# A change to a kernel

A Trainium2 kernel in raw Bass. Each change is traced through the code before it is run; then its result is given, and at the end why.

## The inputs

From the reference program:

~~~python
D_MODEL = 1024
BATCH = 1
SEQ = 256
DEPTH = 1
CHUNK = 64
Q_BLOCK = 128
ATT_HEADS = 8
ATT_HEAD_DIM = 64
ATT_WIDTH = ATT_HEADS * ATT_HEAD_DIM
IDX_HEADS = 8
IDX_DIM = 64
TOPK_MAX = 256
REL_BUCKETS = 32
REL_MAX_DIST = 1024
CONV_CH = 512
CONV_WIDTH = 31
N_BRANCH = 2
PEER_HEADS = 8
N_KEYS = 128
N_EXPERTS = N_KEYS * N_KEYS
PEER_QDIM = 256
PEER_HALF = PEER_QDIM // 2
PEER_TOPK = 16
PEER_TOKEN_BLOCK = 128
PLE_DIM = 256
EPS = 1e-6
IN_WIDTHS = (ATT_WIDTH, ATT_WIDTH, ATT_WIDTH, IDX_HEADS * IDX_DIM, IDX_DIM, IDX_HEADS, 2 * CONV_CH, N_BRANCH * D_MODEL)
IN_TOTAL = 3 * ATT_WIDTH + IDX_HEADS * IDX_DIM + IDX_DIM + IDX_HEADS + 2 * CONV_CH + N_BRANCH * D_MODEL
CTX_LEN = 256
GRID_W = 64
D_MIX = D_MODEL
D_CONV = D_MIX // 2
D_RWKV = D_MIX - D_CONV
RWKV_HEAD = 64
RWKV_HEADS = D_RWKV // RWKV_HEAD
W_LORA = 64
A_LORA = 64
G_LORA = 128
N_DIR = 2
D_FF = ((8 * D_MODEL // 3 + 127) // 128) * 128
PROJ = 3 * D_CONV + 3 * D_RWKV + W_LORA + A_LORA + G_LORA
def setup_inputs(seed=0):
    out = dict(first_inputs(seed))
    for name, value in second_inputs(seed + 1).items():
        if name != "x":
            out[name + "_2"] = value
    return out
def setup_inputs(seed=0):
    import zlib
    import numpy as np
    out = dict(_drawn_inputs(seed))
    spreads = {}
    factors = {'rel_bias': 3.026,
     'b_gate': 5.868,
     'q_norm_g': 3.935,
     'k_norm_g': 4.287,
     'conv_ln_b': 3.869,
     'ple_norm_g': 6.212,
     'ctx_2': 8.0,
     'c_ctx_2': 8.0,
     'ada_b_2': 4.541,
     'rw_w0_2': 3.631,
     'rw_w_up_2': 8.0,
     'rw_a0_2': 2.868,
     'rw_k_k_2': 24.172,
     'rw_k_a_2': 8.0,
     'rw_ln_g_2': 5.931,
     'rw_ln_b_2': 64.0,
     'ffn_conv_b_2': 40.77,
     'norm2_g_2': 3.113}
    for name, (base, spread) in spreads.items():
        noise = np.random.default_rng([zlib.crc32(name.encode()), seed]).standard_normal(out[name].shape)
        drawn = base * np.exp(spread * noise) if base else spread * noise
        out[name] = __import__('jax').numpy.asarray(drawn.astype(out[name].dtype))
    for name, factor in factors.items():
        out[name] = (out[name] * factor).astype(out[name].dtype)
    return out
~~~

## The kernel

This version passes the check below. Parts that the changes do not touch are left out, as marked.

~~~python
from contextlib import ExitStack
import math
import numpy as np
import concourse.bass as bass
from concourse import mybir
F32 = mybir.dt.float32
U32 = mybir.dt.uint32
ALU = mybir.AluOpType
ACT = mybir.ActivationFunctionType
AX_X = mybir.AxisListType.X
P = 128
T = 256
TB = T // P
D = 1024
DC = D // P
AH = 8
# ... lines 17 to 19 left out
CC = CONV_CH // P
TOPK = 64
IDX_SCALE = (64 ** -0.5) * (8 ** -0.5)
REL_BUCKETS, REL_MAX = 32, 1024
PH, NK, PK = 8, 128, 16
NSEL = PH * PK
QUARTERS = 4
HEADS = PH // QUARTERS
# ... lines 28 to 36 left out
DECAY_SCALE = math.exp(-0.5)
# ... lines 38 to 41 left out
RING = 8
GROUP = 2
QUADS, QP = 4, 32
ADA_SLOTS = 4
WSLOTS = 2
# ... lines 47 to 100 left out
    half = REL_BUCKETS // 2
# ... lines 102 to 150 left out
def build(nc, dram, out_dram):
# ... lines 152 to 157 left out
    with ExitStack() as ctx:
        sems = {}
        def S(name):
            if name not in sems:
                sems[name] = ctx.enter_context(nc.semaphore(name))
            return sems[name]
# ... lines 164 to 182 left out
        xres = sb("xres", [P, TB, D])
        actT = sb("actT", [P, DC, T])
# ... lines 185 to 191 left out
        def K(name, p=P):
            at, n = KC[name]
            return const[0:p, at:at + n]
        def C(name, i=0, n=1):
            at = SC[name][0] + i
            return small[:, at:at + n]
        PS = whole(ctx.enter_context(nc.psum_tensor("psum", [P, 8, 512], F32)), [P, 8, 512])
        G = [PS[:, 2 * i:2 * i + 2, :].rearrange("p i n -> p (i n)") for i in range(2)]
        AUX = PS[:, 4:8, :]
# ... lines 201 to 213 left out
        ycv = chunks(CC)
# ... lines 215 to 219 left out
        mixT = chunks(DC)
        toep = r.take(AH * T).rearrange("p (s t) -> p s t", s=AH)
# ... lines 222 to 251 left out
        diag = r.take(RING * QP).rearrange("p (g n) -> p g n", g=RING)
# ... lines 253 to 261 left out
        qpT = chunks(16)
# ... lines 263 to 265 left out
        keysT = r.take(2 * PH * NK).rearrange("p (g n) -> p g n", g=2 * PH)
        gbc = r.take(D)
        r = rest
        sc = [r.take(2 * PH * NK).rearrange("p (g n) -> p g n", g=2 * PH) for _ in range(TB)]
# ... lines 270 to 289 left out
        def scan_memory(full, r, free, beside=None):
# ... lines 291 to 377 left out
        UPPER_HALF = ("att_out0", "att_out1")
# ... lines 379 to 385 left out
        def home(i):
            name, width, parts = tiles[i]
            n, first = parts[0][1] * width, upper_half(name)
# ... lines 389 to 393 left out
        for i, (name, _, parts) in enumerate(tiles):
# ... lines 395 to 397 left out
        def sp_weights(sp):
            for i, (name, width, parts) in enumerate(tiles):
# ... lines 400 to 410 left out
                former = ring_at.get(name, 0) - (2 * WSLOTS if name in UPPER_HALF else WSLOTS)
                if former >= 0:
                    sp.wait_ge(S("tile_done"), tile_at[in_ring[former]] + 1)
# ... lines 414 to 418 left out
        def pe_tile(pe, name, buffer=True):
            i = tile_at[name]
            _, width, parts = tiles[i]
            pe.wait_ge(landed(i), landed_at[i])
            if buffer and i >= 2:
                pe.wait_ge(S(f"freed{i % 2}"), i // 2)
            return home(i), G[i % 2]
        def pe_features(pe, name, act, n_chunks=4):
            w, out = pe_tile(pe, name)
            kc = w.shape[1]
            for c in range(n_chunks):
                for k in range(kc):
                    mm = nc.tensor.matmul(out[:, c * T:(c + 1) * T], w[:, k, c * P:(c + 1) * P], act[:, k, :],
                                          start=(k == 0), stop=(k == kc - 1))
            mm.then_inc(S("tile_done"), 1)
        def pe_tokens(pe, name, act):
            w, out = pe_tile(pe, name)
            kc = w.shape[1]
            for b in range(TB):
                for k in range(kc):
                    mm = nc.tensor.matmul(out[:, b * 512:(b + 1) * 512], act[:, k, b * P:(b + 1) * P], w[:, k, :],
                                          start=(k == 0), stop=(k == kc - 1))
# ... lines 441 to 447 stand in the diff
            eng.wait_ge(S("half_done"), HALF_TILES.index(name) + 1)
            return G[tile_at[name] % 2]
        def product(eng, name, chunks=4):
            i = tile_at[name]
            eng.wait_ge(S("tile_done"), i + 1)
            return G[i % 2]
        def freed(name):
            return S(f"freed{tile_at[name] % 2}")
        def feat(ps, n=4):
            return ps[:, 0:n * T].rearrange("p (c t) -> p c t", c=n)
        def toks(ps):
            return ps[:, :].rearrange("p (b n) -> p b n", b=TB)
        ACT_LOADS = ("lora", "ctx", "pT", "gup", "fg")
        def act_load(act, name, dst, src):
            if ACT_LOADS.index(name):
                act.wait_ge(S("act_load"), 16 * ACT_LOADS.index(name))
# ... lines 464 to 469 left out
        def act_norm(act, tag, src, dst, col, ready=(), gain=False):
# ... lines 471 to 476 left out
            nc.scalar.activation(stat[:, col + 2:col + 4], stat[:, col:col + 2], ACT.Sqrt, scale=1.0 / D,
                                 bias=K("eps")).then_inc(S("norm_root"), 1)
            if not gain:
                act.wait_ge(S("norm_recip"), so_far(tag, 1, 1))
                nc.scalar.activation(dst[:, 0, :], src[:, 0, :], ACT.Copy,
                                     scale=stat[:, col + 4:col + 5]).then_inc(S("normed_ok"), 1)
        def dve_norm(dve, steps, tag, src, dst, col, gain=None, ready=()):
# ... lines 484 to 513 left out
        def copy_turned(eng, tag, banks, gain, shift, dst, odd, which=None):
            for i in range(odd, DC // 2, 2) if which is None else which:
                eng.wait_ge(S("turn_pe"), so_far(tag, DC // 2, i + 1))
                for c in (2 * i, 2 * i + 1):
# ... lines 518 to 524 left out
                    else:
                        ins = nc.scalar.activation(dst[:, c, :], ps, ACT.Identity, scale=g,
                                                   bias=shift(c) if shift else 0.0)
                ins.then_inc(S("turn_dve" if odd else "turn_act"), 1)
        def turned(eng, tag):
            eng.wait_ge(S("turn_act"), so_far(tag, 2, 2))
            eng.wait_ge(S("turn_dve"), so_far(tag, 2, 2))
        aux = [AUX[:, i, :] for i in range(4)]
        ROOT_COLS = dict(n1=0, n2=8, n3=16, n4=32, n5=40, n6=48)
        ROOT_STEPS = dict(act=dict(n1=("s00", "root0", "root1"),
                                   n2=("s00", "s10", "e", "s01", "root0", "root1"),
                                   n3=("s00", "s10", "e", "root0", "root1"),
                                   n4=("s00", "s10", "e", "s01", "root0", "root1"),
# ... lines 538 to 544 stand in the diff
                                   n6=("rec0", "out0", "s11", "rec1", "out1_0", "out1_1")))
        def norm_at(who, tag, step):
            tags = list(ROOT_COLS)
            return sum(len(ROOT_STEPS[who][x]) for x in tags[:tags.index(tag)]) + ROOT_STEPS[who][tag].index(step) + 1
        def square_sum(tag, b, i):
            at = ROOT_COLS[tag] + b + 2 * i
            return stat[:, at:at + 1]
        def root_of(tag, b):
            at = ROOT_COLS[tag] + 6 + b
            return stat[:, at:at + 1]
        def halves_of(a, b, i=None):
            return a[:, b, :] if i is None else a[:, b, 512 * i:512 * (i + 1)]
# ... lines 557 to 563 left out
        def act_first_half(act, tag):
            act.wait_ge(S("norm_act"), norm_at("act", tag, "s10"))
            at = ROOT_COLS[tag]
            nc.scalar.activation(stat[:, at + 4:at + 6], stat[:, at:at + 2], ACT.Identity, scale=1.0 / D,
                                 bias=K("eps")).then_inc(S("norm_act"), 1)
        def act_root(act, tag, b, whole_sum=False):
            if whole_sum:
                if b:
                    act.wait_ge(S("norm_dve"), norm_at("dve", tag, "s10"))
                else:
                    act.wait_ge(S("norm_act"), norm_at("act", tag, "s00"))
                bias = K("eps")
            else:
                if b:
                    act.wait_ge(S("norm_dve"), norm_at("dve", tag, "s11"))
                    act.wait_ge(S("norm_act"), norm_at("act", tag, "e"))
                else:
                    act.wait_ge(S("norm_act"), norm_at("act", tag, "s01"))
                bias = stat[:, ROOT_COLS[tag] + 4 + b:ROOT_COLS[tag] + 5 + b]
            nc.scalar.activation(root_of(tag, b), square_sum(tag, b, 0 if whole_sum else 1), ACT.Sqrt, scale=1.0 / D,
                                 bias=bias).then_inc(S("norm_act"), 1)
        FUNCTIONS = ("n3", "ple", "n4", "n6", "gelu", "n1", "n2")
        def act_function(tag, func):
            at = 56 + FUNCTIONS.index(tag)
            nc.scalar.activation(stat[:, at:at + 1], K("eps"), func)
        def dve_squares(dve, tag, junk, i=1):
            src = halves_of(xres, 1, i)
            nc.vector.tensor_tensor_reduce(junk, src, src, 1.0, 0.0, ALU.mult, ALU.add,
                                           square_sum(tag, 1, i or 0)).then_inc(S("norm_dve"), 1)
        def dve_reciprocal(dve, tag, b):
# ... lines 594 to 599 stand in the diff
                nc.vector.tensor_scalar(norm_diag[:, b, :], K("ident"), root_of(tag, b), None, ALU.mult).then_inc(
                    S("norm_dve"), 1)
        CHUNK_LEAD = 2
# ... lines 603 to 609 stand in the diff
                    for b in range(TB):
                        if c == 0:
                            pe.wait_ge(S("norm_dve"), norm_at("dve", tag, f"diag{b}"))
                        mm = nc.tensor.matmul(chunk_bank(c)[:, b * P:(b + 1) * P], xres[:, b, c * P:(c + 1) * P],
                                              norm_diag[:, b, :], start=True, stop=True)
                    mm.then_inc(S("chunk_pe"), 1)
                k = c - CHUNK_LEAD
                if k < 0:
                    continue
                if k == 0:
                    w, out = pe_tile(pe, name)
                pe.wait_ge(S("chunk_dve" if k % 2 else "chunk_act"), chunks_before(tag) // 2 + k // 2 + 1)
                for i in range(TB):
                    if tokens:
                        mm = nc.tensor.matmul(out[:, i * 512:(i + 1) * 512], actT[:, k, i * P:(i + 1) * P], w[:, k, :],
                                              start=(k == 0), stop=(k == DC - 1))
                    else:
                        mm = nc.tensor.matmul(out[:, 2 * i * T:(2 * i + 1) * T], w[:, k, 2 * i * P:(2 * i + 1) * P],
                                              actT[:, k, :], start=(k == 0), stop=(k == DC - 1))
            if not tokens:
                for i in range(2):
                    for k in range(DC):
                        mm = nc.tensor.matmul(out[:, (2 * i + 1) * T:(2 * i + 2) * T],
                                              w[:, k, (2 * i + 1) * P:(2 * i + 2) * P], actT[:, k, :],
                                              start=(k == 0), stop=(k == DC - 1))
            mm.then_inc(S("tile_done"), 1)
        def copy_chunks(eng, tag, gain, shift, odd):
            for c in range(odd, DC, 2):
                eng.wait_ge(S("chunk_pe"), chunks_before(tag) + c + 1)
                ps = chunk_bank(c)
                if odd:
                    if shift:
                        ins = nc.vector.tensor_scalar(actT[:, c, :], ps, gain(c), shift(c), ALU.mult, ALU.add)
                    else:
                        ins = nc.vector.tensor_scalar(actT[:, c, :], ps, gain(c), None, ALU.mult)
                else:
                    ins = nc.scalar.activation(actT[:, c, :], ps, ACT.Identity, scale=gain(c),
                                               bias=shift(c) if shift else 0.0)
                ins.then_inc(S("chunk_dve" if odd else "chunk_act"), 1)
# ... lines 649 to 652 left out
        def pe_project(pe):
            pe.wait_ge(S("const_in"), 16)
            pe.wait_ge(S("rel_in"), 32)
            nc.tensor.matmul(AUX[0:AH, 0, 0:3 * P], relb, onehot, start=True, stop=True).then_inc(S("rel_pe"), 1)
            pe.wait_ge(S("rel_cp"), 1)
            pe_norm_tile(pe, "n1", "glu_g")
            pe.wait_ge(S("const_rest"), 16)
            pe_features(pe, "glu_a", actT)
# ... lines 661 to 667 stand in the diff
            pe_features(pe, "qi", actT)
            w, out = pe_tile(pe, "kiwi")
            for b in range(TB):
                for k in range(DC):
                    mm = nc.tensor.matmul(out[:, 512 * b:512 * b + P + AH], actT[:, k, b * P:(b + 1) * P], w[:, k, 0:P + AH],
                                          start=(k == 0), stop=(k == DC - 1))
# ... lines 674 to 680 stand in the diff
                    mm = nc.tensor.transpose(AUX[:, 2 * (g // 2) + at // 512, at % 512:at % 512 + P],
                                             qk[:, g, c * P:(c + 1) * P], K("ident"))
            mm.then_inc(S("qk_t"), 1)
            wait_freed(pe, "kiwi")
            for b in range(TB):
                mm = nc.tensor.transpose(G[tile_at["kiwi"] % 2][:, b * P:(b + 1) * P], ki_tok[:, b, :], K("ident"))
            mm.then_inc(S("qk_t"), 1)
            gate0 = pe_features_by_chunk(pe, "gate0", actT)
            next(gate0)
# ... lines 690 to 758 left out
        def pe_mix(pe):
            pe.wait_ge(S("av_cp"), TB)
            for i in range(2):
                pe_features(pe, f"att_out{i}", attT)
            w, out = pe_tile(pe, "mix_out0")
            for half in range(2):
                pe.wait_ge(S("mix_ok"), 2 * half + 2)
                for b in range(TB):
                    for k in range(4 * half, 4 * half + 4):
# ... lines 768 to 774 stand in the diff
            act.wait_ge(S("x_in"), 16)
            act_squares(act, "n1", 0, junk=junk_0)
            act.wait_ge(S("rel_pe"), 1)
            nc.scalar.copy(hbias, AUX[0:AH, 0, 0:3 * P]).then_inc(S("rel_cp"), 1)
            act_root(act, "n1", 0, whole_sum=True)
            act_root(act, "n1", 1, whole_sum=True)
            act.wait_ge(S("small_in"), 16)
            copy_chunks(act, "n1", lambda c: C("attn_g", c), None, 0)
            act.wait_ge(S("c_in"), 16)
# ... lines 784 to 791 stand in the diff
            act.wait_ge(freed("q"), tile_at["q"] // 2 + 1)
            nc.scalar.activation(qksq, qk, ACT.Square).then_inc(S("qk_sq"), 1)
            nc.scalar.copy(vtok, toks(product(act, "v"))).then_inc(freed("v"), 1)
            act.wait_ge(S("qk_ss"), 1)
            nc.scalar.activation(qks, qks, ACT.Sqrt, scale=1.0 / HD, bias=K("eps")).then_inc(S("qk_rt"), 1)
            nc.scalar.copy(qiT, feat(product(act, "qi"))).then_inc(freed("qi"), 1)
            out = product(act, "kiwi")
            nc.scalar.copy(ki_tok, toks(out)[:, :, 0:P])
            nc.scalar.copy(wi, toks(out)[:, :, P:P + AH]).then_inc(freed("kiwi"), 1)
            act.wait_ge(freed("kiwi"), tile_at["kiwi"] // 2 + 1)
            act.wait_ge(freed("qi"), tile_at["qi"] // 2 + 1)
            act.wait_ge(S("qk_t"), 1)
            nc.scalar.activation(qT, AUX[:, 0:2, :].rearrange("p i (c t) -> p (i c) t", t=T), ACT.Copy,
                                 scale=C("q_g")).then_inc(S("qT_cp"), 1)
            act.wait_ge(S("qk_t"), 2)
            nc.scalar.copy(kiT, G[tile_at["kiwi"] % 2][:, 0:T]).then_inc(S("qi_cp"), 2)
# ... lines 808 to 813 left out
            def gates_of(i):
                ps = feat(product(act, f"gate{i}"))
                for c in range(4):
                    ins = nc.scalar.activation(gates[:, 4 * i + c, :], ps[:, c, :], ACT.Sigmoid,
                                               bias=C("b_gate", 4 * i + c))
                ins.then_inc(freed(f"gate{i}"), 1)
# ... lines 820 to 822 left out
            nc.scalar.activation(lnr, AUX[:, 1, 0:T], ACT.Sqrt, bias=K("eps")).then_inc(S("cv_rt"), 1)
            act.wait_ge(S("cv_dve"), 3)
            for c in range(CC):
                nc.scalar.activation(cvT[:, c, :], ycv[:, c, :], ACT.Silu, scale=C("conv_ln_g", c),
                                     bias=C("conv_ln_b", c)).then_inc(S("cvT_ok"), 1)
            for b in range(TB):
# ... lines 829 to 834 left out
                nc.scalar.copy(prT[:, 0:m, :], AUX[:, 0:m // 4, :].rearrange("p i (h t) -> p (i h) t", t=P)).then_inc(
                    S("pt_cp"), 1)
                act.wait_ge(S("av_pe"), b + 1)
                nc.scalar.copy(attT[:, :, b * P:(b + 1) * P],
                               AUX[:, 0, :].rearrange("p (c t) -> p c t", c=4)).then_inc(S("av_cp"), 1)
        def dve_first(dve, st):
# ... lines 841 to 849 left out
            def some(n):
                for _ in range(n):
                    next(mod, None)
# ... lines 853 to 906 left out
            st.link(nc.vector.tensor_tensor(ycv, ycv, AUX[:, 0:1, 0:T].to_broadcast([P, CC, T]), ALU.subtract))
            nc.vector.tensor_tensor(ysq, ycv, ycv, ALU.mult).then_inc(S("cv_dve"), 1)
            some(8)
            dve.wait_ge(S("cv_rt"), 1)
            st.link(nc.vector.reciprocal(lnr, lnr))
            nc.vector.tensor_tensor(ycv, ycv, lnr.unsqueeze(1).to_broadcast([P, CC, T]), ALU.mult).then_inc(S("cv_dve"), 1)
            for b in range(TB):
                n = P * (b + 1)
                if b:
# ... lines 916 to 922 stand in the diff
                st.link(nc.vector.scalar_tensor_tensor(logit[:, :, 0:n], aux_slots(n), HD ** -0.5, bias8[:, :, 0:n],
                                                       ALU.mult, ALU.add))
                st.link(nc.vector.tensor_reduce(smax, logit[:, :, 0:n], AX_X, ALU.max))
                nc.vector.tensor_tensor(logit[:, :, 0:n], logit[:, :, 0:n], bc(smax, P, AH, n),
                                        ALU.subtract).then_inc(S("lg_sub"), 1)
# ... lines 928 to 934 left out
            for i in range(2):
                if i:
                    some(3)
                dve.wait_ge(freed("gate2"), tile_at["gate2"] // 2 + 1)
                dve.wait_ge(freed("gate3"), tile_at["gate3"] // 2 + 1)
                nc.vector.tensor_tensor(mixT[:, 4 * i:4 * i + 4, :], feat(product(dve, f"conv_out{i}")),
                                        gates[:, DC + 4 * i:DC + 4 * i + 4, :], ALU.mult).then_inc(
                                            freed(f"conv_out{i}"), 1)
            for i in range(2):
                some(3)
                nc.vector.tensor_tensor(ysq, feat(product(dve, f"att_out{i}")), gates[:, 4 * i:4 * i + 4, :],
                                        ALU.mult).then_inc(freed(f"att_out{i}"), 1)
                dve.wait_ge(freed(f"att_out{i}"), tile_at[f"att_out{i}"] // 2 + 1)
                nc.vector.tensor_tensor(mixT[:, 4 * i:4 * i + 4, :], mixT[:, 4 * i:4 * i + 4, :], ysq,
# ... lines 949 to 955 stand in the diff
            dst = xres[:, :, 0:512]
            nc.vector.tensor_tensor(dst, toks(product(dve, f"{name}0")), dst, ALU.add).then_inc(freed(f"{name}0"), 1)
            between()
            for b in range(TB):
                dst = halves_of(xres, b, 1)
                nc.vector.tensor_tensor(dst, toks(half_product(dve, f"{name}1", b))[:, b, :], dst, ALU.add).then_inc(
                    freed(f"{name}1") if b else S("norm_dve"), 1)
        def wait_freed(eng, name):
            eng.wait_ge(freed(name), tile_at[name] // 2 + 1)
        CONST_HEAD = KC["flip"][0]
        def sp_start(sp):
            sp.dma_start(xres, dram["x"].rearrange("(b p) d -> p b d", p=P)).then_inc(S("x_in"), 16)
            sp.dma_start(const[:, 0:CONST_HEAD], dram["const"][:, 0:CONST_HEAD]).then_inc(S("const_in"), 16)
            sp.dma_start(small[:, :], dram["small"]).then_inc(S("small_in"), 16)
        def pool_first(pool):
            pool.dma_start(relb, dram["rel_bias"]).then_inc(S("rel_in"), 16)
            pool.dma_start(onehot, dram["onehot"]).then_inc(S("rel_in"), 16)
            pool.wait_ge(S("rel_cp"), 1)
# ... lines 974 to 977 left out
            pool.dma_start(keysT, dram["keysT"]).then_inc(S("keys_in"), 16)
            pool.dma_start(gbc, dram["ffn_norm_g"].partition_broadcast(P)).then_inc(S("keys_in"), 16)
            pool.wait_ge(S("chunk_pe"), DC)
            pool.dma_start(silu_c.rearrange("p n k -> p (n k)"), dram["cc"].partition_broadcast(P)).then_inc(S("c_in"), 16)
            pool_modulation(pool, range(2 * DC), adaw)
        def pool_modulation(pool, which, slots):
            for j in which:
                if j >= ADA_SLOTS:
                    pool.wait_ge(S("ada_used"), j - ADA_SLOTS + 1)
# ... lines 987 to 992 left out
        def dve_modulation(dve, st):
            dve.wait_ge(S("silu_c"), 1)
            for j in range(2 * DC):
                slot = j % ADA_SLOTS
                dve.wait_ge(S(f"ada_in{slot}"), 16 * (j // ADA_SLOTS + 1))
                for n in range(2):
                    rest = (1.0, 0.0, ALU.mult, ALU.add, modT[:, j, n:n + 1])
                    w, c = adaw[:, slot, :], silu_c[:, n, :]
                    if n:
                        nc.vector.tensor_tensor_reduce(w, w, c, *rest).then_inc(S("ada_used"), 1)
# ... lines 1003 to 1007 left out
        def dve_late_modulation(dve, st):
            dve.wait_ge(S("silu_c"), 2)
            for j in range(2 * DC, 6 * DC):
# ... lines 1011 to 1013 left out
                nc.vector.tensor_tensor_reduce(w, w, late_c, 1.0, 0.0, ALU.mult, ALU.add,
                                               modT[:, j, 0:1]).then_inc(S("ada_used"), 1)
                yield
            dve.wait_ge(S("ada_used"), 6 * DC)
            dve_scales(dve, st, slice(2 * DC, 6 * DC), 1, ("x2",))
            yield
        def dve_scales(dve, st, part, n, norms):
            dst = modT[:, part, 0:n]
            bias = C("ada_b", part.start, part.stop - part.start)
            st.link(nc.vector.tensor_tensor(dst, dst, bc(bias, P, part.stop - part.start, n), ALU.add))
            for norm in norms:
                g, first, n, gain = NORMS[norm]
# ... lines 1026 to 1031 left out
        PER_TURN = RING // GROUP
        TURNS = NSEL // RING
        GROUPS = PER_TURN * TURNS
        SUMS = AUX[:, 0:2, :]
        SUM_READS = 3
        assert TURNS * RING == NSEL and RING % QUADS == 0 and GROUP * 2 == QUADS
        def rows_ahead(b, t, g):
            return t * RING + (NSEL * b + g * GROUP)
        def turn_slots(b, t, first=0, count=RING):
            for k in range(first, first + count):
                n = NSEL * b + k
# ... lines 1043 to 1048 stand in the diff
        FIRST = {what: AUX[:, i, 0:HEADS * PK] for i, what in enumerate("eg")}
        def pe_spread(pe, what, turn, dst):
            pe.wait_ge(S(f"spread_{what}_in"), turn + 1)
            if turn:
                pe.wait_ge(S("sc_cp"), QUARTERS * TB)
            if turn:
                pe.wait_ge(S("eidx_ok" if what == "e" else "gates_done"), turn)
            src = spread_e if what == "e" else spread_g
            n = HEADS * PK
            for j in range(QUADS):
                mm = nc.tensor.matmul(dst[QP * j:QP * (j + 1), :], K("ident_q"), src[:, n * j:n * (j + 1)],
                                      start=True, stop=True)
            mm.then_inc(S(f"spread_{what}"), 1)
# ... lines 1062 to 1071 left out
        def sp_last_tokens(sp):
            sp.wait_ge(S("normed_out"), 16)
# ... lines 1074 to 1088 left out
        def act_quads(act):
            product(act, "ctx_v")
            for g in range(QUADS):
                act.wait_ge(S("quads_pe"), QUADS * (QUADS if g == QUADS - 1 else g + 1))
                nc.scalar.copy(quad_row(1, g), G[g % 2]).then_inc(S("quads_cp"), 1)
                yield
        def act_quad_tokens(act, half):
            for j in range(QUADS):
                src = normed_rows[0:P].rearrange("(g t) d -> t g d", g=QUADS)
# ... lines 1098 to 1122 stand in the diff
            for c in range(4):
                for k in range(kc):
                    mm = nc.tensor.matmul(out[:, c * T:(c + 1) * T], w[:, k, c * P:(c + 1) * P], act[:, k, :],
                                          start=(k == 0), stop=(k == kc - 1))
                if c == 3:
# ... lines 1128 to 1138 stand in the diff
            for b in range(TB):
                act_squares(act, "n2", b, 0)
            act_first_half(act, "n2")
# ... lines 1142 to 1181 stand in the diff
            act.wait_ge(S("gate_sub"), QUARTERS * b + quarter + 1)
# ... lines 1183 to 1195 stand in the diff
            for _ in mod:
                pass
            dve.wait_ge(S("ada_used"), 2 * DC)
            st.settle()
# ... lines 1200 to 1205 stand in the diff
            n_s = 2 * n_h
            scores = sc[b][:, 2 * heads[0]:2 * heads[-1] + 2, :]
            turn = QUARTERS * b + quarter
            dve.wait_ge(S("sc_cp"), TB * quarter + b + 1)
            for g in range(n_s):
# ... lines 1211 to 1295 left out
        def pool_rows(pool):
            for n in range(TB * NSEL):
# ... lines 1298 to 1300 left out
                if n >= RING:
                    former = divmod(n - RING, NSEL)
# ... lines 1303 to 1321 left out
        def act_group(act, b, t, g, count):
# ... lines 1323 to 1327 left out
            for j in range(count):
                nc.scalar.activation(acts[:, g, j:j + 1], gelu[:, g, j:j + 1], ACT.Copy,
                                     scale=gate[:, b, bass.ds(t * RING + (g * GROUP + j), 1)]).then_inc(S("acts_ok"), 1)
            for k, pos, n, filled in turn_slots(b, t, g * GROUP, count):
                j = k - g * GROUP
                act.wait_ge(S("acts_ok"), rows_ahead(b, t, g) + j + 1)
                nc.scalar.activation(diag[:, pos, :], K("ident_q"), ACT.Copy,
                                     scale=acts[:, g, j:j + 1]).then_inc(S("diag_ok"), 1)
# ... lines 1336 to 1338 left out
        def pe_group(pe, b, t, g, count):
            pe.wait_ge(S("diag_ok"), rows_ahead(b, t, g) + count)
            for i in range(2):
                for k, pos, n, filled in turn_slots(b, t, g * GROUP, count):
                    first = isinstance(t, int) and t == 0 and k < QUADS
# ... lines 1344 to 1422 left out
            pe_norm_tile(pe, "n3", "ple_gate0", tokens=True)
# ... lines 1424 to 1438 left out
        NORMS = dict(x1=(0, 0, 0, "norm1_g"), ctx=(1, 0, 1, "norm1_g"), x2=(2, 3 * DC, 0, "norm2_g"))
# ... lines 1440 to 1883 left out
                        mm = nc.tensor.transpose(aux[2 + i % 2][:, at:at + P], cnormed[:, b, c * P:(c + 1) * P], K("ident"))
# ... lines 1885 to 1896 left out
                            mm.then_inc(S("tile_done"), 1)
# ... lines 1898 to 1902 left out
            act.wait_ge(S("tile_done"), tile_at["peer_q3"] + 1)
# ... lines 1904 to 1924 left out
            dve.wait_ge(S("tile_done"), tile_at["peer_q3"] + 1)
# ... lines 1926 to 1932 left out
        def all_of(steps):
            for _ in steps:
                pass
        def pe_x_in(pe):
            pe_norm_tile(pe, "n4", "x_k")
# ... lines 1938 to 1973 left out
                    mm.then_inc(S("tile_done"), 1)
# ... lines 1975 to 2093 left out
            out_steps(pairs[TB * RC:]).then_inc(S("tile_done"), 1)
# ... lines 2095 to 2105 left out
            nc.tensor.transpose(AUX[0:4 * DC, 0, 0:P], modT[:, 2 * DC:6 * DC, 0], K("ident")).then_inc(S("gates_turned"), 1)
# ... lines 2107 to 2180 left out
        def pe_ff(pe):
            pe_norm_tile(pe, "n5", "up0")
# ... lines 2183 to 2195 left out
                mm.then_inc(S("tile_done"), 1)
            pe.wait_ge(S("ff_ok"), FC)
            late = []
            for i in (n_tiles - 2, n_tiles - 1):
                w, _ = pe_tile(pe, f"down{i}", buffer=False)
# ... lines 2201 to 2209 left out
        def act_ff(act):
# ... lines 2211 to 2222 left out
            for i in range(FC // 2):
# ... lines 2224 to 2231 left out
                for c in range(2):
                    nc.scalar.activation(fsil[:, at + c, :], facc[:, at + c, :], ACT.Silu,
                                         bias=C("ffn_b", 2 * i + c)).then_inc(S("fsil_ok"), 1)
# ... lines 2235 to 2303 left out
        def scan_stages(m, t):
# ... lines 2305 to 2312 left out
            def direction(d):
                return dict(pe=lambda e: in_turns(pe_direction(e, m, t, d), (1, 0, 0, 0, 0, 0, 1, 0, 2)),
                            act=lambda e: in_turns(act_direction(e, m, t, d), (1, 1, 1, 2, 2, 0, 3, 0, 1)),
                            dve=lambda e, st: in_turns(dve_direction(e, st, m, t, d), (1, 1, 2, 1 + d, 2, 2, 2, 1, 1)),
                            pieces=9)
# ... lines 2318 to 2324 left out
        def select_stage(b, quarter):
            return dict(pe=lambda pe: pe_select(pe, b, quarter), act=lambda act: act_select(act, b, quarter), dve=lambda dve, st: dve_select(dve, st, b, quarter),
                        pieces=SELECT_PIECES)
# ... lines 2328 to 2332 left out
        beside = [select_stage(b, q) for b in range(TB) for q in range(QUARTERS) if b or q]
        n_first = len(beside)
        pieces = [[] for _ in range(SELECT_EVERY * (n_first - 1) + SELECT_PIECES)]
# ... lines 2336 to 2338 left out
        early = [dict(act=act_ctx_norm, dve=dve_ctx_norm, pieces=1),
                 dict(pe=pe_ctx_in, act=act_ctx_in, dve=dve_ctx_in, pieces=17)]
        scan = list(scan_stages(ctx_m, "c"))
        early.append(scan.pop(0))
        early.append(dict(pe=pe_quads, act=act_quads, pieces=QUADS))
        turn = SELECT_EVERY * (SPREAD_BEFORE - 2) + SELECT_PIECES
        for f in early:
            for k in range(f["pieces"]):
                pieces[turn].append((len(beside), k))
# ... lines 2348 to 2356 stand in the diff
        for i, f in enumerate(beside[n_first:], n_first):
            for k in range(f["pieces"]):
                if k in f.get("joined", ()):
                    pieces[-1].append((i, k))
                else:
                    pieces.append([(i, k)])
            pieces += [[]] * f.get("rest", 0)
        n_groups = TB * GROUPS
        pieces[GROUPS + 4].append((len(beside), 0))
        beside.append(dict(act=act_ple_load, pieces=1))
        pieces[-1].append((len(beside), 0))
        beside.append(dict(act=act_block0_squares, pieces=1))
# ... lines 2369 to 2386 left out
        def run_order(engine, call, rows_of, rows_end):
            for kind, *what in order:
                if kind == "stage":
                    functions, _ = what
# ... lines 2391 to 2394 left out
                beside, pieces = what
# ... lines 2396 to 2399 left out
                while turn < n_groups:
                    b, first = divmod(turn, GROUPS)
# ... lines 2402 to 2426 left out
        def _(sp):
# ... lines 2428 to 2431 left out
        def _(pe):
            run_order("pe", lambda f: f(pe), lambda b, i, j: pe_rows(pe, b, i, j), lambda b: None)
        @block.scalar
        def _(act):
            run_order("act", lambda f: f(act), lambda b, i, j: groups_of_rows(act, act_group, b, i, j), lambda b: None)
        @block.vector
        def _(dve):
# ... lines 2439 to 2442 left out
        def _(pool):
# ... lines 2444 to 2504 left out
~~~

## The check

Each version is built for the chip and then run in the instruction-level simulator with its race detector on. The run must end, and the outputs must be finite and agree with the reference within bounds. A version can fail by a data race, a semaphore race, a deadlock, NaN or inf, wrong values, a read of memory that it has not written, or a refusal by the build. The simulator fills memory that was never written with NaN and refuses most reads of bytes that still belong to an earlier tile.

## Change 1, to the kernel above

~~~diff
--- before.py
+++ after.py
@@ -441,7 +441,7 @@
                 if b == 0 and name in HALF_TILES:
                     mm.then_inc(S("half_done"), 1)
             mm.then_inc(S("tile_done"), 1)
-        HALF_TILES = ("mix_out1", "ple_gate1", "rw_out1")
+        HALF_TILES = ("mix_out1", "peer_q0", "ple_gate1", "rw_out1")
         def half_product(eng, name, b):
             if b:
                 return product(eng, name)
@@ -538,7 +538,7 @@
                                    n5=("s00", "s10", "e", "s01", "root0", "root1"),
                                    n6=("s00", "root0", "s10", "e", "root1")),
                           dve=dict(n1=("s10", "rec0", "diag0", "rec1", "diag1"),
-                                   n2=("add0", "s11", "rec0", "diag0", "rec1", "diag1", "row0", "row1"),
+                                   n2=("add0", "rec0", "diag0", "s11", "rec1", "diag1", "row0", "row1"),
                                    n3=("s11", "rec0", "diag0", "rec1", "diag1"),
                                    n4=("s11", "rec0", "diag0", "rec1", "diag1"),
                                    n5=("s11", "rec0", "diag0", "rec1", "diag1"),
@@ -594,6 +594,44 @@
             dve.wait_ge(S("norm_act"), norm_at("act", tag, f"root{b}"))
             nc.vector.reciprocal(root_of(tag, b), root_of(tag, b)).then_inc(S("norm_dve"), 1)
             dve.wait_ge(S("norm_dve"), norm_at("dve", tag, f"rec{b}"))
+        block_diag = ycv[:, 0, :].rearrange("p (b n) -> p b n", b=TB)
+        def dve_block_diagonal(dve, b):
+            dve_reciprocal(dve, "n2", b)
+            nc.vector.tensor_scalar(block_diag[:, b, :], K("ident"), root_of("n2", b), None, ALU.mult).then_inc(
+                S("norm_dve"), 1)
+        BLOCK_BANKS = ((0, 1, 2, 3, 0, 1, 2, 3), (0, 1, 2, 3, 0, 1, 3, 1))
+        def block_chunk(b, c):
+            return AUX[:, BLOCK_BANKS[b][c], 0:P]
+        def block_chunk_copied(pe, b, c):
+            pe.wait_ge(S("chunk_dve" if c % 2 else "chunk_act"), (chunks_before("n2") + DC * b) // 2 + c // 2 + 1)
+        def pe_block_chunks(pe, b, chunks):
+            pe.wait_ge(S("norm_dve"), norm_at("dve", "n2", f"diag{b}"))
+            for c in chunks:
+                for former in range(c):
+                    if BLOCK_BANKS[b][former] == BLOCK_BANKS[b][c]:
+                        block_chunk_copied(pe, b, former)
+                nc.tensor.matmul(block_chunk(b, c), xres[:, b, c * P:(c + 1) * P], block_diag[:, b, :],
+                                 start=True, stop=True).then_inc(S("chunk_pe"), 1)
+        def copy_block_chunks(eng, b, odd, first=0, end=DC):
+            for c in range(first + odd, end, 2):
+                eng.wait_ge(S("chunk_pe"), chunks_before("n2") + DC * b + c + 1)
+                dst = actT[:, c, b * P:(b + 1) * P]
+                if odd:
+                    nc.vector.tensor_scalar(dst, block_chunk(b, c), C("ffn_g", c), None, ALU.mult).then_inc(
+                        S("chunk_dve"), 1)
+                else:
+                    nc.scalar.activation(dst, block_chunk(b, c), ACT.Identity, scale=C("ffn_g", c),
+                                         bias=0.0).then_inc(S("chunk_act"), 1)
+        def pe_first_query(pe, b, w, out):
+            for c in range(4):
+                for k in range(DC):
+                    if c == 0:
+                        block_chunk_copied(pe, b, k)
+                    mm = nc.tensor.matmul(out[:, c * T + b * P:c * T + (b + 1) * P], w[:, k, c * P:(c + 1) * P],
+                                          actT[:, k, b * P:(b + 1) * P], start=(k == 0), stop=(k == DC - 1))
+                if c == 3:
+                    mm.then_inc(S("tile_done" if b else "half_done"), 1)
+                yield
         def dve_diagonals(dve, tag):
             for b in range(TB):
                 dve_reciprocal(dve, tag, b)
@@ -603,7 +641,7 @@
         def chunk_bank(c):
             return aux[c % 4][:, (c // 4) * T:(c // 4 + 1) * T]
         def chunks_before(tag):
-            return DC * ("n1", "n2", "n3", "n4", "n5").index(tag)
+            return DC * dict(n1=0, n2=1, n3=3, n4=4, n5=5)[tag]
         def pe_norm_tile(pe, tag, name, tokens=False):
             for c in range(DC + CHUNK_LEAD):
                 if c < DC:
@@ -661,7 +699,7 @@
             pe.wait_ge(S("rel_in"), 64)
             for i in range(4):
                 mm = nc.tensor.matmul(aux[i], K("flip"), toepf[:, 512 * i:512 * (i + 1)], start=True, stop=True)
-            mm.then_inc(S("toep_pe"), 1)
+            mm.then_inc(S("rel_pe"), 1)
             pe_tokens(pe, "q", actT)
             pe_tokens(pe, "k", actT)
             pe_tokens(pe, "v", actT)
@@ -674,7 +712,7 @@
             mm.then_inc(S("tile_done"), 1)
         def pe_attention(pe):
             pe.wait_ge(S("qk_n"), 1)
-            pe.wait_ge(S("toep_cp"), 1)
+            pe.wait_ge(S("rel_cp"), 2)
             for g in range(4):
                 for c in range(4):
                     at = c * T + (g % 2) * P
@@ -768,7 +806,6 @@
                         mm = nc.tensor.matmul(out[:, b * 512:(b + 1) * 512], mixT[:, k, b * P:(b + 1) * P], w[:, k, :],
                                               start=(k == 0), stop=(k == DC - 1))
             mm.then_inc(S("tile_done"), 1)
-            pe_tokens(pe, "mix_out1", mixT)
         def act_first(act):
             act.wait_ge(S("const_in"), 16)
             act_function("n1", ACT.Sqrt)
@@ -784,8 +821,8 @@
             nc.scalar.activation(silu_c, silu_c, ACT.Silu).then_inc(S("silu_c"), 1)
             act.wait_ge(S("const_rest"), 16)
             nc.scalar.activation(sg, feat(product(act, "glu_g")), ACT.Sigmoid).then_inc(freed("glu_g"), 1)
-            act.wait_ge(S("toep_pe"), 1)
-            nc.scalar.copy(toep, AUX[:, :, :].rearrange("p i (h t) -> p (i h) t", h=2)).then_inc(S("toep_cp"), 1)
+            act.wait_ge(S("rel_pe"), 2)
+            nc.scalar.copy(toep, AUX[:, :, :].rearrange("p i (h t) -> p (i h) t", h=2)).then_inc(S("rel_cp"), 1)
             for g, name in enumerate(("q", "k")):
                 nc.scalar.copy(qk[:, 2 * g:2 * g + 2, :], toks(product(act, name))).then_inc(freed(name), 1)
             act.wait_ge(freed("k"), tile_at["k"] // 2 + 1)
@@ -916,7 +953,7 @@
                     dve.wait_ge(S("pt_pe"), b)
                     some(2)
                 off = T - n
-                dve.wait_ge(S("toep_cp"), 1)
+                dve.wait_ge(S("rel_cp"), 2)
                 st.link(nc.vector.tensor_tensor(bias8[:, :, 0:n], toep[:, :, off:off + n],
                                                 work[:, b, 0:n].unsqueeze(1).to_broadcast([P, AH, n]), ALU.add))
                 dve.wait_ge(S("lg_pe"), b + 1)
@@ -949,7 +986,13 @@
                                         ALU.add).then_inc(S("mix_ok"), 2)
                 dve.wait_ge(S("mix_ok"), 2 * i + 2)
             some(10)
-            add_product(dve, "mix_out", "x1", lambda: some(8))
+            dst = xres[:, :, 0:512]
+            nc.vector.tensor_tensor(dst, toks(product(dve, "mix_out0")), dst, ALU.add).then_inc(freed("mix_out0"), 1)
+            some(8)
+            wait_freed(dve, "mix_out0")
+            dst = halves_of(xres, 0, 1)
+            nc.vector.tensor_tensor(dst, toks(half_product(dve, "mix_out1", 0))[:, 0, :], dst, ALU.add).then_inc(
+                S("norm_dve"), 1)
             return mod
         bias8 = biasm.rearrange("p (s t) -> p s t", s=AH)
         def add_product(dve, name, tag, between):
@@ -1043,6 +1086,7 @@
                 yield k, n % RING, t * RING + n, t + n // RING + 1
         SELECT_PIECES = 10
         SELECT_EVERY = 8
+        LATE_PIECES = 8
         def score_bank(quarter, b):
             return 2 + b
         SPREAD = {what: AUX[:, 2 + i, 0:HEADS * PK] for i, what in enumerate("eg")}
@@ -1098,25 +1142,53 @@
                 act.dma_start((normed, high)[half][QP * j:QP * (j + 1), :, :], src[:, 2 * half:2 * half + 2, :]).then_inc(
                     S(f"quad_in{half}"), 16)
         def pe_queries(pe):
-            pe_norm_tile(pe, "n2", "peer_q0")
+            w, out = pe_tile(pe, "mix_out1")
+            def mix(b, chunks):
+                for k in chunks:
+                    mm = nc.tensor.matmul(out[:, b * 512:(b + 1) * 512], mixT[:, k, b * P:(b + 1) * P], w[:, k, :],
+                                          start=(k == 0), stop=(k == DC - 1))
+                return mm
+            mix(0, range(DC)).then_inc(S("half_done"), 1)
+            mix(1, range(3))
+            pe_block_chunks(pe, 0, range(4))
+            mix(1, range(3, 6))
+            pe_block_chunks(pe, 0, range(4, DC))
+            mix(1, range(6, DC)).then_inc(S("tile_done"), 1)
+            tile = pe_tile(pe, "peer_q0")
+            query = pe_first_query(pe, 0, *tile)
+            next(query)
+            next(query)
+            pe_block_chunks(pe, 1, range(4))
+            next(query)
+            pe_block_chunks(pe, 1, range(4, 6))
+            next(query)
+            pe_block_chunks(pe, 1, range(6, DC))
+            block_chunk_copied(pe, 1, 2)
             pe.wait_ge(S("keys_in"), 32)
-            for i in range(QUARTERS - 2):
-                if i:
-                    pe_features(pe, f"peer_q{i}", actT)
-                pe_scores(pe, i)
+            pe.wait_ge(S("query_half"), 1)
+            pe_score(pe, 0, 0)
+            all_of(pe_first_query(pe, 1, *tile))
+            second = pe_features_by_chunk(pe, "peer_q1", actT)
+            next(second)
+            wait_freed(pe, "peer_q0")
+            pe_score(pe, 0, 1)
+            next(second)
+            next(second)
             pe_spread(pe, "e", 0, FIRST["e"])
-            for c in pe_features_by_chunk(pe, f"peer_q{QUARTERS - 2}", actT):
-                if c == 1:
-                    pe_spread(pe, "g", 0, FIRST["g"])
+            all_of(second)
+            pe_spread(pe, "g", 0, FIRST["g"])
+            pe_scores(pe, 1)
+        def pe_score(pe, i, b):
+            if i:
+                pe.wait_ge(S("sc_cp"), TB * (i - 1) + b + 1)
+            for g in range(4 * i, 4 * i + 4):
+                mm = nc.tensor.matmul(AUX[:, score_bank(i, b), (g % 4) * P:(g % 4 + 1) * P],
+                                      qpT[:, g, b * P:(b + 1) * P], keysT[:, g, :], start=True, stop=True)
+            mm.then_inc(S("sc_pe"), 1)
         def pe_scores(pe, i):
             wait_freed(pe, f"peer_q{i}")
             for b in range(TB):
-                if i:
-                    pe.wait_ge(S("sc_cp"), TB * (i - 1) + b + 1)
-                for g in range(4 * i, 4 * i + 4):
-                    mm = nc.tensor.matmul(AUX[:, score_bank(i, b), (g % 4) * P:(g % 4 + 1) * P],
-                                          qpT[:, g, b * P:(b + 1) * P], keysT[:, g, :], start=True, stop=True)
-                mm.then_inc(S("sc_pe"), 1)
+                pe_score(pe, i, b)
         def pe_features_by_chunk(pe, name, act):
             w, out = pe_tile(pe, name)
             kc = w.shape[1]
@@ -1128,11 +1200,16 @@
                     mm.then_inc(S("tile_done"), 1)
                 yield c
         def pe_late_queries(pe):
-            pe_scores(pe, QUARTERS - 2)
-            for _ in pe_features_by_chunk(pe, f"peer_q{QUARTERS - 1}", actT):
-                yield
-            pe_scores(pe, QUARTERS - 1)
-            yield
+            for i in range(2, QUARTERS):
+                chunks = pe_features_by_chunk(pe, f"peer_q{i}", actT)
+                next(chunks)
+                next(chunks)
+                yield
+                all_of(chunks)
+                yield
+                yield
+                pe_scores(pe, i)
+                yield
         def act_queries(act):
             act_function("n2", ACT.Sqrt)
             wait_freed(act, "mix_out0")
@@ -1142,40 +1219,42 @@
             act.wait_ge(S("norm_dve"), norm_at("dve", "n2", "add0"))
             act_squares(act, "n2", 0, 1)
             act_root(act, "n2", 0)
+            copy_block_chunks(act, 0, 0)
             act_root(act, "n2", 1)
-            copy_chunks(act, "n2", lambda c: C("ffn_g", c), None, 0)
             act.wait_ge(S("norm_dve"), norm_at("dve", "n2", "row1"))
             act.dma_start(normed_rows.rearrange("(b p) d -> p b d", p=P), normed).then_inc(S("normed_out"), 16)
-            for i in range(QUARTERS - 2):
-                act_query(act, i)
-                if i == 0:
-                    act.wait_ge(S("ada_used"), 2 * DC)
-                act_scores(act, i)
-                if i == 0:
-                    act.wait_ge(S("normed_out"), 16)
-                    act.wait_ge(S("chunk_pe"), chunks_before("n2") + DC)
-                    for half in range(2):
-                        act_quad_tokens(act, half)
+            copy_block_chunks(act, 1, 0, 0, 6)
+            nc.scalar.copy(qpT[:, 0:4, 0:P], feat(half_product(act, "peer_q0", 0))[:, :, 0:P]).then_inc(S("query_half"), 1)
+            copy_block_chunks(act, 1, 0, 6)
+            act.wait_ge(S("ada_used"), 2 * DC)
+            act_score(act, 0, 0)
+            act.wait_ge(S("normed_out"), 16)
+            for half in range(2):
+                act_quad_tokens(act, half)
+            nc.scalar.copy(qpT[:, 0:4, P:2 * P], feat(product(act, "peer_q0"))[:, :, P:2 * P]).then_inc(freed("peer_q0"), 1)
+            act_score(act, 0, 1)
             for _ in act_select(act, 0, 0):
                 pass
             nc.scalar.activation(stat[:, 60:61], K("eps"), ACT.Gelu_apprx_tanh)
-            act_query(act, QUARTERS - 2)
+            act_query(act, 1)
+            act_scores(act, 1)
         def act_query(act, i):
             nc.scalar.copy(qpT[:, 4 * i:4 * i + 4, :], feat(product(act, f"peer_q{i}"))).then_inc(freed(f"peer_q{i}"), 1)
+        def act_score(act, i, b):
+            act.wait_ge(S("sc_pe"), TB * i + b + 1)
+            nc.scalar.copy(sc[b][:, 4 * i:4 * i + 4, :],
+                           AUX[:, score_bank(i, b), :].rearrange("p (g n) -> p g n", n=P)).then_inc(S("sc_cp"), 1)
         def act_scores(act, i):
             for b in range(TB):
-                act.wait_ge(S("sc_pe"), TB * i + b + 1)
-                nc.scalar.copy(sc[b][:, 4 * i:4 * i + 4, :],
-                               AUX[:, score_bank(i, b), :].rearrange("p (g n) -> p g n", n=P)).then_inc(S("sc_cp"), 1)
+                act_score(act, i, b)
         def act_late_queries(act):
-            act_scores(act, QUARTERS - 2)
-            yield
-            for _ in range(2):
-                yield
-            act_query(act, QUARTERS - 1)
-            yield
-            act_scores(act, QUARTERS - 1)
-            yield
+            for i in range(2, QUARTERS):
+                yield
+                act_query(act, i)
+                yield
+                yield
+                act_scores(act, i)
+                yield
         def act_select(act, b, quarter):
             for _ in range(5):
                 yield
@@ -1183,13 +1262,15 @@
             nc.scalar.activation(tsc, tsc, ACT.Exp).then_inc(S("gate_exp"), 1)
             yield
         def dve_queries(dve, st, mod):
-            wait_freed(dve, "mix_out0")
+            dve_block_diagonal(dve, 0)
+            copy_block_chunks(dve, 0, 1)
+            dst = halves_of(xres, 1, 1)
+            nc.vector.tensor_tensor(dst, toks(half_product(dve, "mix_out1", 1))[:, 1, :], dst, ALU.add).then_inc(
+                freed("mix_out1"), 1)
             wait_freed(dve, "mix_out1")
             dve_squares(dve, "n2", normed_flat[:, 0:512])
-            dve_diagonals(dve, "n2")
-            copy_chunks(dve, "n2", lambda c: C("ffn_g", c), None, 1)
+            dve_block_diagonal(dve, 1)
             dve.wait_ge(S("keys_in"), 32)
-            dve.wait_ge(S("chunk_pe"), chunks_before("n2") + DC)
             for b in range(TB):
                 nc.vector.scalar_tensor_tensor(normed[:, b, :], xres[:, b, :], root_of("n2", b), gbc,
                                                ALU.mult, ALU.mult).then_inc(S("norm_dve"), 1)
@@ -1200,6 +1281,7 @@
             dve_scales(dve, st, slice(0, 2 * DC), 2, ("x1", "ctx"))
             st.run(nc.vector.tensor_scalar(onemka, C("k_a", 0, RC), -1.0, 1.0, ALU.mult, ALU.add))
             st.settle()
+            copy_block_chunks(dve, 1, 1)
         def dve_select(dve, st, b, quarter):
             heads = range(quarter * PH // QUARTERS, (quarter + 1) * PH // QUARTERS)
             n_h = len(heads)
@@ -2348,9 +2430,9 @@
                 turn += 1
             beside.append(f)
         assert turn <= len(pieces)
-        for k in range(QUARTERS + 1):
+        for k in range(LATE_PIECES):
             pieces[k].append((len(beside), k))
-        beside.append(dict(pe=pe_late_queries, act=act_late_queries, pieces=QUARTERS + 1))
+        beside.append(dict(pe=pe_late_queries, act=act_late_queries, pieces=LATE_PIECES))
         n_first = len(beside)
         beside += scan
         beside += [dict(pe=pe_ple_proj, act=act_ple_proj, pieces=2)]
~~~

### Trace

1. The hunks in order:
   - `HALF_TILES` gains `peer_q0`, and the n2 list for `norm_dve` puts `s11` after `diag0`.
   - `block_diag` in `ycv[:, 0, :]` is new, with per-block chunk matmuls, copies and a two-half first query (AUX banks, `chunk_*`, `half_done`).
   - `chunks_before` becomes a table.
   - `toep_pe`/`toep_cp` become the second counts of `rel_pe`/`rel_cp`.
   - `mix_out1` moves from `pe_mix` to `pe_queries`, and its adds are split over `dve_first` and `dve_queries`.
   - `LATE_PIECES = 8` is new.
   - `pe_queries`, `act_queries` and `dve_queries` are reordered, with `query_half` new.
   - The late queries compute tiles 2 and 3 over eight pieces.

2. The `norm_dve` counts for n2. DVE issues add0, then rec0 and diag0 in `dve_block_diagonal(dve, 0)`, then the squares (s11), then rec1, diag1, row0, row1. That is exactly the new list. `freed("mix_out1")` carries the block 1 add. ACT issues s00, s10, e, s01, root0, root1, and root1 waits for s11. DVE reaches s11 after copying block 0's odd chunks, which need only diag0. No cycle forms here.

3. Chunk counts. n1 leaves `chunk_pe` 8 and `chunk_act`/`chunk_dve` 4. Block 0 brings 16 and 8, block 1 brings 24 and 12. n3 now starts at 3*8 = 24, so its copy thresholds start after 12. `half_done` rises to 1 at `mix(0, range(DC))` and to 2 at query b=0, c=3; the indices ask for 1 and 2, and `ple_gate1` then asks for 3. The counts agree.

4. Could `rel_pe` or `rel_cp` be met by the wrong increment? PE raises `rel_pe` to 1 and then waits `rel_cp` 1 before the flip matmuls raise it to 2. ACT makes both `rel_cp` increments in order, so pool's `rel_cp >= 1` means the first. Closed.

5. Bank reuse in block 0. Chunks 0-3 use AUX banks 0-3. Chunk 4 waits `chunk_act >= 5`, chunk 5 waits `chunk_dve >= 5`, chunk 7 waits `chunk_dve >= 6`. Before block 1, `pe_first_query(pe, 0)` at c=0 waits for all eight copies (8 and 8). The Trainium skill's PSUM page says two engines on one bank and quadrant collide. Each chunk owns a bank until copied, so none do.

6. Bank reuse in block 1, banks (0,1,2,3,0,1,3,1). Chunk 4 waits `chunk_act >= 9`, chunk 5 waits `chunk_dve >= 9`, chunk 6 waits for chunk 3 (`chunk_dve >= 10`), and chunk 7 waits for 1 and 5 (9 and 11). `block_chunk_copied(pe, 1, 2)` waits `chunk_act >= 10` before score 0 writes bank 2. ACT reads chunk 6 from bank 3 during that score, a different bank. Score (0,1) in bank 3 follows `pe_first_query(pe, 1)`, which waits for every copy. Disjoint.

7. Does that schedule deadlock? ACT copies chunks 0, 2, 4, the last at `chunk_pe >= 21`. PE issues chunk 4 after three query steps, then chunk 5 needs DVE's copy of chunk 1. DVE reaches it after the rows and `ada_used`, neither needing the later PE steps. PE then finishes query b=0, raising `half_done` to 2. ACT copies that half and raises `query_half`. PE issues chunks 6 and 7, which need only DVE copies 3 and 5. ACT then copies chunk 6. No wait points backwards.

8. The G banks. The half query result spans both banks of the pair, but PE waits `query_half` before writing b=1 there. For `mix_out1`, DVE reads the b=0 bank while PE fills the b=1 bank, and the b=1 bank is read after `tile_done`. In the mix, interleaved chunk matmuls with `start=True` hit AUX banks only, so the open group's written bits survive. In the query each group of eight k finishes before the next start in its bank.

9. Who else owns `ycv[:, 0, :]`? Its last reader is the Silu into `cvT`. That precedes conv_out, whose product DVE waited for before mix. The keys load is issued before attention starts, so `keysT` must be apart. The addresses of `qpT` against `ycv` are left out. An alias there would matter, because `qpT` half 0 is written before PE reads `block_diag[:, 1]` for chunks 6 and 7. Nothing printed shows one.

10. Data waits removed. DVE no longer waits for `chunk_pe` before writing `normed`, and PE's new matmuls read `xres` and `ycv`, not `norm_diag`. ACT's quad loads lose the same wait, but the preceding `act_score(act, 0, 0)` needs `sc_pe` 1, issued after all 24 chunks. The `sc` write still follows `ada_used >= 2 * DC`. `xres[:, 0]` is complete at diag0 through s01 and add0; `xres[:, 1]` at diag1 through s11 and `freed("mix_out1")`. `normed` is written after rec1, which covers the squares' junk.

11. First spreads. `FIRST["e"]` is bank 0 and `FIRST["g"]` bank 1; chunks 4 and 7 were copied by then. Spread e needs select (0,0), which needs `sc_cp >= 1`, and score (0,0) is copied early. Spread g needs ACT's Exp, which comes after `act_score(act, 0, 1)`; PE issued that score already. `peer_q1` is finished before spread g, so `act_query(act, 1)` also proceeds.

12. Late pieces. PE for i=2 issues chunks 0-1, chunks 2-3, nothing, scores in pieces 0-3; i=3 takes pieces 4-7. ACT copies the query in pieces 1 and 5 and scores in 3 and 7. That is eight on each side. Select (0,2) starts at piece 8 and needs `sc_cp >= 5`, given in piece 3; (0,3) starts at 16 and needs 7.

13. Is there a cycle in `pe_spread`? For turn 1 it waits `sc_cp >= 8`, and the last scores are now issued in piece 7, formerly piece 4. Select stages sit ahead of late queries inside a piece, so a turn 1 spread in piece 7 or earlier would hang PE. ACT's Exp sits in piece 5 of ten, so spread g is later than that. The piece of the e spread in `pe_select` is left out, so this stays unconfirmed; a spread in the last two pieces is compatible.

14. Weighing. Counts, banks and waits agree in all printed lines. The riskiest new access is PE's reuse of the AUX banks in block 1 beside ACT and DVE copies, closed by `block_chunk_copied(pe, b, former)`. What remains is the unseen spread piece, a possible hang, and the unseen placement of `qpT`. The forecast is a pass.

Verdict before the run: it passes the check (chance of passing: 71 in 100).

### Result

The version passed the check. It also gave the right result on a Trainium2 chip.

## Why change 1 passed

A near version failed with a data race:

~~~text
PsumBankConflict: PSUM bank conflict (core 0): Activation READ(psum) and the earlier PE WRITE(psum) both use PSUM bank 4, partitions 0-31, and nothing orders them: the earlier instruction is PE instruction #514 and engine Activation is only synchronized with PE instructions through #508.
Prior Instruction I-776 :  PE Matmult out=[dt.float32@psum_set+2432:[[4096, 128], [1, 128]]] in=[dt.float32@arena_set+2168:[[35488, 128], [1, 128]], dt.float32@xres_set+768:[[2048, 128], [1, 128]]] start_tensor_calc=True stop_tensor_calc=True tile_size=(128, 128) tile_position=(0, 0)  update:S[chunk_pe]++1
[cut]
~~~

From that version to this one (the hunks that bear on the fault; one other is left out):

~~~diff
--- before.py
+++ after.py
@@ -600,20 +600,26 @@
             nc.vector.tensor_scalar(block_diag[:, b, :], K("ident"), root_of("n2", b), None, ALU.mult).then_inc(
                 S("norm_dve"), 1)
-        def block_chunk(c):
-            return AUX[:, c % 2, (c // 2) * P:(c // 2 + 1) * P]
-        def pe_block_chunks(pe, b):
+        BLOCK_BANKS = ((0, 1, 2, 3, 0, 1, 2, 3), (0, 1, 2, 3, 0, 1, 3, 1))
+        def block_chunk(b, c):
+            return AUX[:, BLOCK_BANKS[b][c], 0:P]
+        def block_chunk_copied(pe, b, c):
+            pe.wait_ge(S("chunk_dve" if c % 2 else "chunk_act"), (chunks_before("n2") + DC * b) // 2 + c // 2 + 1)
+        def pe_block_chunks(pe, b, chunks):
             pe.wait_ge(S("norm_dve"), norm_at("dve", "n2", f"diag{b}"))
-            for c in range(DC):
-                nc.tensor.matmul(block_chunk(c), xres[:, b, c * P:(c + 1) * P], block_diag[:, b, :],
+            for c in chunks:
+                for former in range(c):
+                    if BLOCK_BANKS[b][former] == BLOCK_BANKS[b][c]:
+                        block_chunk_copied(pe, b, former)
+                nc.tensor.matmul(block_chunk(b, c), xres[:, b, c * P:(c + 1) * P], block_diag[:, b, :],
                                  start=True, stop=True).then_inc(S("chunk_pe"), 1)
-        def copy_block_chunks(eng, b, odd):
-            for c in range(odd, DC, 2):
+        def copy_block_chunks(eng, b, odd, first=0, end=DC):
+            for c in range(first + odd, end, 2):
                 eng.wait_ge(S("chunk_pe"), chunks_before("n2") + DC * b + c + 1)
                 dst = actT[:, c, b * P:(b + 1) * P]
                 if odd:
-                    nc.vector.tensor_scalar(dst, block_chunk(c), C("ffn_g", c), None, ALU.mult).then_inc(
+                    nc.vector.tensor_scalar(dst, block_chunk(b, c), C("ffn_g", c), None, ALU.mult).then_inc(
                         S("chunk_dve"), 1)
                 else:
-                    nc.scalar.activation(dst, block_chunk(c), ACT.Identity, scale=C("ffn_g", c),
+                    nc.scalar.activation(dst, block_chunk(b, c), ACT.Identity, scale=C("ffn_g", c),
                                          bias=0.0).then_inc(S("chunk_act"), 1)
         def pe_first_query(pe, b, w, out):
@@ -1142,14 +1150,23 @@
                 return mm
             mix(0, range(DC)).then_inc(S("half_done"), 1)
-            mix(1, range(4))
-            pe_block_chunks(pe, 0)
-            mix(1, range(4, DC)).then_inc(S("tile_done"), 1)
-            query = pe_tile(pe, "peer_q0")
-            pe_first_query(pe, 0, *query)
-            pe_block_chunks(pe, 1)
+            mix(1, range(3))
+            pe_block_chunks(pe, 0, range(4))
+            mix(1, range(3, 6))
+            pe_block_chunks(pe, 0, range(4, DC))
+            mix(1, range(6, DC)).then_inc(S("tile_done"), 1)
+            tile = pe_tile(pe, "peer_q0")
+            query = pe_first_query(pe, 0, *tile)
+            next(query)
+            next(query)
+            pe_block_chunks(pe, 1, range(4))
+            next(query)
+            pe_block_chunks(pe, 1, range(4, 6))
+            next(query)
+            pe_block_chunks(pe, 1, range(6, DC))
+            block_chunk_copied(pe, 1, 2)
             pe.wait_ge(S("keys_in"), 32)
             pe.wait_ge(S("query_half"), 1)
             pe_score(pe, 0, 0)
-            pe_first_query(pe, 1, *query)
+            all_of(pe_first_query(pe, 1, *tile))
             second = pe_features_by_chunk(pe, "peer_q1", actT)
             next(second)
@@ -1207,6 +1224,7 @@
             act.wait_ge(S("norm_dve"), norm_at("dve", "n2", "row1"))
             act.dma_start(normed_rows.rearrange("(b p) d -> p b d", p=P), normed).then_inc(S("normed_out"), 16)
+            copy_block_chunks(act, 1, 0, 0, 6)
             nc.scalar.copy(qpT[:, 0:4, 0:P], feat(half_product(act, "peer_q0", 0))[:, :, 0:P]).then_inc(S("query_half"), 1)
-            copy_block_chunks(act, 1, 0)
+            copy_block_chunks(act, 1, 0, 6)
             act.wait_ge(S("ada_used"), 2 * DC)
             act_score(act, 0, 0)
~~~

The easiest place to break is PE writing a later block chunk into a PSUM bank from which ACT or DVE still copies an earlier one.

The near version used `AUX[:, c % 2, (c // 2) * P:(c // 2 + 1) * P]`, so chunks 0, 2, 4 and 6 shared one bank. Its flagged write has `xres_set+768`, which is 6*128, so it is block 0, chunk 6. Its output, `psum_set+2432`, is 4*512 + 384, in bank 4. ACT was ordered only through PE #508, six instructions before #514; likely it was copying chunk 0. The columns were disjoint, but the bank was not.

The rule comes from the message, and the Trainium skill's PSUM page agrees: two engines may not use one bank and quadrant at once.

Now `BLOCK_BANKS` spreads the chunks, and `block_chunk_copied(pe, b, former)` precedes each reuse: block 0 chunk 4 waits `chunk_act` 5, and chunk 6 waits 6. In block 1, chunk 6 goes to bank 3 and `block_chunk_copied(pe, 1, 2)` (`chunk_act` 10) clears bank 2 for the first score.

These waits also need ACT's new order: `copy_block_chunks(act, 1, 0, 0, 6)` stands before the half query copy. With the old order, block 1 chunk 4 would wait for `chunk_act` 9 while ACT waited for `half_done` 2: a deadlock (not run).

The trace in hindsight. The forecast was right. Steps 5 and 6 decided it, with 7 for the absence of a cycle; their counts recompute. Step 2 is false in "which need only diag0": DVE's copy of chunk 5 waits `chunk_pe` 14, and PE issues chunk 4 before that only after `chunk_act` 5, so ACT's copies are needed too. No cycle follows, since `copy_block_chunks(act, 0, 0)` precedes `act_root(act, "n2", 1)`. Step 9 is too strong in "is written before": PE waits for `query_half` only after chunk 7, so nothing orders ACT's write of `qpT` half 0 before the reads for chunks 6 and 7; an alias would be a race either way. Steps 9 and 13 rested on left-out lines, the placement of `qpT` and `keysT` and the piece of the e spread. The pass shows that neither fails in the simulator; the chip run adds a right result.

To carry over. When chunk buffers are repacked so that several chunks share a PSUM bank and quadrant, check for each PE write that every earlier chunk there has been copied, or that its copy waits for this write too, even at disjoint columns. Then check that the copying engine reaches those copies before any wait that depends on the PE work behind them.
